# A change to a kernel

A Trainium2 kernel in Tile. Each change is traced through the code before it is run; then its result is given, and at the end why.

## The inputs

From the reference program:

~~~python
D_MODEL = 1024
BATCH = 1
SEQ = 512
DEPTH = 2
HEAD_DIM = 64
D_MIX = D_MODEL
DN_HEADS = 6
DN_WIDTH = DN_HEADS * HEAD_DIM
FX_HEADS = 6
FX_WIDTH = FX_HEADS * HEAD_DIM
POOL_GROUPS = 4
POOL_WIDTH = D_MIX - DN_WIDTH - FX_WIDTH
POOL_GROUP_DIM = POOL_WIDTH // POOL_GROUPS
POOL_WINDOWS = (2, 4, 8, 16)
CONV_WIDTH = 4
DN_CHUNK = 64
FX_BLOCK = 128
D_FF = 2816
N_EXPERTS = 8
TOP_K = 2
D_FF_EXPERT = 1536
N_DENSE = (DEPTH + 1) // 2
N_MOE = DEPTH // 2
EPS = 1e-6
N_IN = 4 * DN_WIDTH + 2 * DN_HEADS + 3 * FX_WIDTH + FX_HEADS + POOL_WIDTH
F32 = jnp.float32
DEPTH_2 = 1
CHUNK = 64
N_MEM = 256
A_HEADS = 8
A_HEAD_DIM = 64
A_WIDTH = A_HEADS * A_HEAD_DIM
DECAY_LORA = 64
AAA_LORA = 64
GATE_LORA = 128
LNX_EPS = 64e-5
B_BLOCKS = 8
B_WIDTH = 512
B_BLOCK_DIM = B_WIDTH // B_BLOCKS
B_CONV = 4
LRU_C = 8.0
X_HEADS = 4
X_HEAD_DIM = D_MODEL // X_HEADS
FFN_CONV = 3
NORM_EPS = 1e-6
RWKV_COLS = 3 * A_WIDTH + DECAY_LORA + AAA_LORA + GATE_LORA
_drawn_inputs = setup_inputs
def setup_inputs(seed=0):
    out = dict(first_inputs(seed))
    for name, value in second_inputs(seed + 1).items():
        if name != "x":
            out[name + "_2"] = value
    return out
def setup_inputs(seed=0):
    import zlib
    import numpy as np
    out = dict(_drawn_inputs(seed))
    spreads = {}
    factors = {'fx_qnorm': 3.849,
     'fx_knorm': 3.444,
     'b_in_2': 2.725,
     'k_k_2': 8.0,
     'k_a_2': 3.254,
     'lnx_g_2': 4.09,
     'lnx_b_2': 8.0,
     'conv_b_b_2': 3.892,
     'b_rg_a_2': 8.0,
     'b_rg_x_2': 8.0,
     'norm_x_g_2': 8.0,
     'norm_mem_g_2': 7.849,
     'ffn_conv_b_2': 33.618,
     'norm_ffn_g_2': 8.0}
    for name, (base, spread) in spreads.items():
        noise = np.random.default_rng([zlib.crc32(name.encode()), seed]).standard_normal(out[name].shape)
        drawn = base * np.exp(spread * noise) if base else spread * noise
        out[name] = __import__('jax').numpy.asarray(drawn.astype(out[name].dtype))
    for name, factor in factors.items():
        out[name] = (out[name] * factor).astype(out[name].dtype)
    return out
~~~

## The kernel

This version passes the check below. Parts that the changes do not touch are left out, as marked.

~~~python
import numpy as np
from contextlib import ExitStack
import concourse.bass as bass
import concourse.tile as tile
import concourse.bacc as bacc
from concourse import mybir
from concourse.bass_utils import run_bass_kernel_spmd
F32 = mybir.dt.float32
F32R = mybir.dt.float32r
I32 = mybir.dt.int32
U32 = mybir.dt.uint32
AF = mybir.ActivationFunctionType
ALU = mybir.AluOpType
AX = mybir.AxisListType.X
PSUM = bass.MemoryType.PSUM
DRAM = bass.MemoryType.DRAM
D, T, NM = 1024, 512, 256
DFF, DFE, NE = 2816, 1536, 8
CAP, CB = 160, 128
NEG = -1.0e30
EPS = 1e-6
EG = ((0, 8), (8, 12))
FG = ((0, 8), (8, 16), (16, 22))
def _blk(w, m=128):
    k, n = w.shape
    return np.ascontiguousarray(w.reshape(k // 128, 128, n // m, m).transpose(2, 1, 0, 3))
def _col(v):
    return np.ascontiguousarray(np.asarray(v).reshape(-1, 128).T)
def _consts():
    p = np.arange(128)
    c = {}
    c["ident"] = np.eye(128)
    same = (p[:, None] // 64) == (p[None, :] // 64)
    c["tri64"] = same & (p[:, None] <= p[None, :])
# ... lines 35 to 63 left out
CO, CA = _consts()
class Pack:
    def __init__(self):
        self.off, self.cols, self.n = {}, [], 0
    def add(self, name, a):
        a = np.asarray(a)
        assert a.shape[0] == 128 and a.ndim == 2, (name, a.shape)
        self.off[name] = (self.n, a.shape[1])
        self.n += a.shape[1]
        self.cols.append(a)
    def done(self):
        return np.ascontiguousarray(np.concatenate(self.cols, 1))
def prep_mixer(i, l, out, pk):
    w = np.asarray(i["w_in"])[l]
    qkvz, a, b, fx, f, pl = (w[:, :1536], w[:, 1536:1542], w[:, 1542:1548], w[:, 1548:2700],
                             w[:, 2700:2706], w[:, 2706:])
    out[f"wq{l}"] = _blk(np.concatenate([qkvz, pl], 1))
    fv = np.concatenate([fx[:, 768:], a, b, f], 1)
    fk4 = lambda m: np.ascontiguousarray(m.reshape(2, 4, 128, m.shape[1]).transpose(0, 2, 1, 3))
    fk = lambda m: np.ascontiguousarray(m.reshape(4, 2, 128, m.shape[1]).transpose(0, 2, 1, 3))
    out[f"wfv{l}"] = fk(fv)
    out[f"wfx{l}"] = np.stack([fk4(np.concatenate([fx[:, 128 * j:128 * j + 128],
                                                   fx[:, 384 + 128 * j:512 + 128 * j]], 1)) for j in range(3)])
    wo = np.asarray(i["w_out"])[l]
    out[f"wo_a{l}"] = _blk(wo[384:])
    out[f"wo_b{l}"] = _blk(wo[:384])
    P = f"L{l}."
    pk.add(P + "n1", _col(np.asarray(i["norm1"])[l]))
# ... lines 92 to 95 left out
    pk.add(P + "on", np.tile(np.asarray(i["dn_onorm"])[l], 2)[:, None])
# ... lines 97 to 104 left out
def prep_ffn0(i, out):
    out["f_gu"] = np.ascontiguousarray(np.stack([_blk(np.asarray(i["ffn_gate"])[0]),
                                                 _blk(np.asarray(i["ffn_up"])[0])], 1))
    dn = np.asarray(i["ffn_down"])[0]
    for g, (a, b) in enumerate(FG):
        out[f"f_dn{g}"] = _blk(dn[a * 128:b * 128])
def prep_moe(i, out):
    g, u, d = (np.asarray(i["moe_" + n])[0] for n in ("gate", "up", "down"))
    out["e_gu"] = np.ascontiguousarray(np.stack([np.stack([_blk(g[e]), _blk(u[e])], 1) for e in range(NE)]))
    for k, (a, b) in enumerate(EG):
        out[f"e_dn{k}"] = np.ascontiguousarray(np.stack([_blk(d[e][a * 128:b * 128]) for e in range(NE)]))
    gu = np.stack([g.reshape(NE, 8, 128, 2, 768), u.reshape(NE, 8, 128, 2, 768)], 4)
    out["s_gu"] = np.ascontiguousarray(gu.transpose(0, 3, 1, 2, 4, 5)).reshape(NE, 2, 8, 128, 1536)
    out["s_dn"] = np.ascontiguousarray(d.reshape(NE, 12, 128, D))
    out["router"] = np.ascontiguousarray(np.asarray(i["router"])[0].reshape(8, 128, NE).transpose(1, 0, 2))
def prep_b2(i, out, pk):
    g = lambda n: np.asarray(i[n + "_2"])[0]
    P = "B."
# ... lines 123 to 152 left out
def now(g):
    try:
        while True:
            next(g)
    except StopIteration as e:
        return e.value
# ... lines 159 to 161 left out
    def __init__(self, banks):
        self.t, self.n, self.q = 0.0, 0, []
        self.banks = {k: [0.0] * v for k, v in banks.items()}
        self.ev = {}
    def event(self, *k):
        return self.ev.setdefault(k, Event())
    def set(self, lat, *k):
        self.event(*k).t = self.t + lat
    def rel(self, tag, lat=1.0):
        self.banks.setdefault(tag, []).append(self.t + lat)
    def add(self, gen, rank=0):
        self.n += 1
        self.q.append([rank, self.n, gen, 0.0])
    def _ready(self, f):
        w = f[3]
        if isinstance(w, Event):
            return w.t
        if isinstance(w, str):
            b = self.banks[w]
            return min(b) if b else None
        return w
# ... lines 183 to 200 left out
    def __init__(self, nc):
        self.nc, self.F = nc, None
    def _cost(self, r):
        n = int(np.prod(r.shape[1:]))
        if self.F:
            self.F.t += max(n * (4 if r.dtype == F32 else 1) / 2400.0, 0.054)
    def matmul(self, o, l, r, **k):
        self._cost(r)
        return self.nc.tensor.matmul(o, l, r, **k)
    def transpose(self, o, a, i):
        self._cost(i)
        return self.nc.tensor.transpose(o, a, i)
class Net:
    def __init__(self, tc, es, A, po):
        self.tc, self.nc, self.A, self.po = tc, tc.nc, A, po
        self.pe = Tensor(tc.nc)
        self.F = Fibers({})
        pool = lambda n, b, **k: es.enter_context(tc.tile_pool(name=n, bufs=b, **k))
        self.C = pool("c", 1)
        self.W = pool("w", 2)
        self.P = pool("p", 2, space=PSUM)
        self.D = pool("d", 1, space=DRAM)
        nc = self.nc
        self.cst = self.C.tile([128, CA.shape[1]], F32, name="cst")
        nc.scalar.dma_start(self.cst, A["consts"])
        self.epst = {}
    def load_x(self, src):
        self.X = []
        for c in range(8):
            x = self.t("X", "h")
            self.nc.sync.dma_start(x, src[:, c])
            self.X.append(x)
    def spill_x(self):
        d = self.D.tile([128, 8, T], F32, name="xd", tag="xd", bufs=2)
        for c in range(8):
            self.nc.gpsimd.dma_start(d[:, c], self.X[c])
        return d
    def after(self, later, earlier):
        self.tc.add_manual_dep(later.ins, earlier.ins.name,
                               mybir.DependencyInfo(mybir.DependencyClass.NoSync, mybir.DependencyReason.DATA),
                               reason="order")
    def const(self, n):
        o, w = CO[n]
        return self.cst[:, o:o + w]
    def p(self, n, c=None):
        o, w = self.po[n]
        return self.par[:, o:o + w] if c is None else self.par[:, o + c:o + c + 1]
    def bias(self, v):
        if v not in self.epst:
            t = self.C.tile([128, 1], F32, name=f"eps{len(self.epst)}")
            self.nc.vector.memset(t, v)
            self.epst[v] = t
        return self.epst[v]
    def scope(self, bufs):
        self.BUFS = bufs
        es = ExitStack()
        self.M = es.enter_context(self.tc.tile_pool(name="m", bufs=1))
        a = self.A["params2" if "SV" in bufs else "params1"]
        self.par = self.M.tile([128, a.shape[1]], F32, name="par")
        self.nc.scalar.dma_start(self.par, a)
        return es
    B1 = {"x": 16, "h": 16, "z": 8, "t": 5, "u": 3, "g": 4, "q": 6, "B": 2}
    BM = {"h": 8, "t": 3, "u": 3, "rw": 4, "wh": 2, "wl": 2, "xa": 2, "xb": 2, "xh": 2, "xl": 2, "xs": 2,
          "hid": 2, "sg": 2, "hs": 2, "th": 2, "tl": 2, "tsec": 2, "y": 2, "ys": 1}
    B2 = {"x": 16, "h": 12, "t": 5, "u": 3, "q": 6, "MQ": 4, "G": 4, "SV": 1}
    def t(self, name, tag="t", shape=(128, T), dt=F32, bufs=None):
        return self.M.tile(list(shape), dt, name=name, tag=tag, bufs=bufs or self.BUFS.get(tag, 1))
    def sm(self, name, n):
        return self.M.tile([128, n], F32, name=name, tag="s_" + name, bufs=1)
    def ps(self, name="pm", shape=(128, T)):
        return self.P.tile(list(shape), F32, name=name, tag=name, bufs={"pm": 2, "pf": 3, "px": 3}[name])
    def split(self, src, name, tag="x", scale=None):
        nc = self.nc
        hi = self.t(name + "h", tag, dt=F32R)
        lo = self.t(name + "l", {"h": "z"}.get(tag, tag), dt=F32R)
        if scale is None:
            nc.scalar.activation(hi, src, AF.Copy)
            nc.vector.tensor_tensor(lo, src, hi.bitcast(F32), op=ALU.subtract)
        else:
            nc.scalar.activation(hi, src, AF.Copy, scale=scale)
            nc.vector.scalar_tensor_tensor(lo, src, scale, hi.bitcast(F32), op0=ALU.mult, op1=ALU.subtract)
        return hi, lo
    def split2(self, src, hi, lo):
        self.nc.scalar.activation(hi, src, AF.Copy)
        self.nc.vector.tensor_tensor(lo, src, hi.bitcast(F32), op=ALU.subtract)
        return hi, lo
    def hid_tiles(self, n):
        if "SV" not in self.BUFS:
            return [(self.t("hidh", "h", dt=F32R), self.t("hidl", "z", dt=F32R)) for _ in range(n)]
        lo = self.t("hidl", "SV", (128, 8, T), F32R)
        hi = [self.t("hidh", "G", (128, 4, T), F32R) for _ in range(2)]
        return [(hi[k // 4][:, k % 4], lo[:, k]) for k in range(n)]
    def wload(self, src, dims, eng=None):
        nc = self.nc
        n = int(np.prod(dims))
        raw = self.W.tile([128, 1024], F32, name="raw")[:, :n]
        hi = self.W.tile([128, 1024], F32R, name="whi")[:, :n]
        nc.sync.dma_start(raw, src)
        nc.scalar.activation(hi, raw, AF.Copy)
        lo = self.W.tile([128, 1024], F32R, name="wlo")[:, :n]
# ... lines 301 to 306 left out
    def acc(self, ps, ops, first=True, last=True, skip=False):
        n = len(ops)
        for j, (l, r) in enumerate(ops):
            self.pe.matmul(ps, l, r, start=first and j == 0, stop=last and j == n - 1,
                                  skip_group_check=skip)
    def mm3(self, ps, trip, first=True, last=True):
        ops = []
        for (wh, wl, ah, al) in trip:
            ops += [(wh, ah), (wh, al), (wl, ah)]
        self.acc(ps, ops, first, last)
    def lin(self, ps, w, acts, first=True, last=True):
        self.mm3(ps, [(w[0][:, k], w[1][:, k], a[0], a[1]) for k, a in enumerate(acts)], first, last)
    def norm_split(self, g):
        nc = self.nc
        acc = self.t("nacc")
        acts = []
        for c in range(8):
            acts.append(self.split(self.X[c], "xs", "x", g[:, c:c + 1]))
            if c == 0:
                nc.scalar.activation(acc, self.X[c], AF.Square)
            else:
                sq = self.t("nsq")
                nc.scalar.activation(sq, self.X[c], AF.Square)
                nc.vector.tensor_tensor(acc, acc, sq, op=ALU.add)
        return acts, acc
    def rstd(self, acc, n=D, eps=EPS, tag="pm"):
        return now(self.rstd_(acc, n, eps, tag))
    def rstd_(self, acc, n=D, eps=EPS, tag="px", done=lambda r: None):
        nc = self.nc
        w = acc.shape[-1] // 128
        yield tag
        ps = self.ps(tag)
        for i in range(w):
            self.pe.matmul(ps[:, i:i + 1], acc[:, 128 * i:128 * i + 128], self.const("ones")[:, 0:1],
                           start=True, stop=True)
        r = self.C.tile([128, 4], F32, name="rtm", tag="rtm", bufs=2)[:, :w]
        nc.scalar.activation(r, ps[:, :w], AF.Sqrt, scale=1.0 / n, bias=self.bias(eps))
        nc.vector.reciprocal(r, r)
        self.F.rel(tag, 0.8)
        done(r)
        dg = self.t("rdg")[:, :128 * w]
        for i in range(w):
            nc.vector.tensor_scalar(dg[:, 128 * i:128 * i + 128], self.const("ident"), r[:, i:i + 1], None,
                                    op0=ALU.mult)
        yield 3.0
        yield tag
        pb = self.ps(tag)[:, :128 * w]
        self.pe.matmul(pb, self.const("ones"), dg, start=True, stop=True)
        R = self.t("Rbc", "R", bufs=1)[:, :128 * w]
        nc.scalar.activation(R, pb, AF.Copy)
        self.F.rel(tag, 1.0)
        return R, r
    def tinv(self, nj, B):
        nc, c32 = self.nc, self.const
        NU = 8 * nj
# ... lines 362 to 376 left out
        for i in range(1, 16):
            pr = self.t("ipr")[:, :2 * i * i].rearrange("p (t k j) -> p t k j", t=2, k=i)
            A_ = lv(Lt, i * 32, [[528, 2], [0, i], [1, i]])
            T_ = lv(Tl, 0, [[528, 2], [1, i], [32, i]])
# ... lines 381 to 388 left out
        F = self.F
        yield 16.0
        for j in range(nj):
            yield "px"
            psY = self.ps("px", (128, 8, 32))
# ... lines 394 to 398 left out
            Y = self.t("Y5", shape=(128, 8, 32), tag="t")
# ... lines 400 to 404 left out
            psT = self.ps("px", (128, 2, 8, 32))
# ... lines 406 to 416 left out
        for j in range(nj):
            yield "px"
            psY = self.ps("px", (128, 8, 32))
# ... lines 420 to 423 left out
            Y = self.t("Y6", shape=(128, 8, 32), tag="t")
# ... lines 425 to 430 left out
            psU = self.ps("px", (128, 8, 32))
# ... lines 432 to 443 left out
    def tok_T(self, src, shift=0):
        nc = self.nc
        ps = self.ps("px", (128, 8, 64))
        idt = self.const("ident")
        for c in range(8):
            for q in (0, 64):
                o = (q + shift) % 128
                self.pe.matmul(ps[o:o + 64, c], src[q:q + 64, 64 * c:64 * c + 64], idt[q:q + 64, q:q + 64],
                                 start=True, stop=True)
        return ps
# ... lines 454 to 458 left out
        nc.scalar.activation(e, ab, AF.Exp, scale=-1.0)
        nc.vector.tensor_scalar(u, e, 1.0, None, op0=ALU.add)
        nc.scalar.activation(l, u, AF.Ln)
        nc.vector.tensor_scalar(d, u, -1.0, None, op0=ALU.add)
        nc.vector.tensor_tensor(d, e, d, op=ALU.subtract)
        nc.vector.reciprocal(u, u)
        nc.vector.tensor_tensor(d, d, u, op=ALU.mult)
        nc.vector.tensor_tensor(l, l, d, op=ALU.add)
        nc.vector.scalar_tensor_tensor(l, z, 0.0, l, op0=ALU.max, op1=ALU.add)
        return l
    def tm_group(self, src, kb, w, acts, outs, shared=False, eng=None):
        nb = 8 // kb
        for b in range(nb):
            hi, lo = self.wload(src[b], (kb, w), eng)
            for n in range(len(outs)):
                ns = slice(128 * n, 128 * n + 128)
                ops = []
                for kk in range(kb):
                    ah, al = acts[kb * b + kk]
                    ops += [(ah[:, ns], hi[:, kk]), (ah[:, ns], lo[:, kk]), (al[:, ns], hi[:, kk])]
                self.acc(outs[n], ops, b == 0 and not (shared and n % 2), b == nb - 1, shared)
    def stream(self, specs):
        specs, ahead = iter(specs), []
        def load():
            for a in specs:
                ahead.append(self.wload(*a))
                break
        def get():
            w = ahead.pop(0)
            load()
            return w
        load()
        return get
    def glin(self, ps, w, acts, first=True, last=True):
        n = len(acts)
        for k, a in enumerate(acts):
            self.mm3(ps, [(w[0][:, k], w[1][:, k], a[0], a[1])], first and k == 0, last and k == n - 1)
            yield 0
    def mixer(self, l):
        nc, A, L = self.nc, self.A, f"L{l}."
        F = self.F = self.pe.F = Fibers({"pm": 2, "pf": 3, "px": 3})
        on, done, rel = F.event, F.set, F.rel
        acts, acc = self.norm_split(self.p(L + "n1"))
        xd = self.spill_x()
        ident, bones, tri64 = self.const("ident"), self.const("bones"), self.const("tri64")
        g = {}
        cx = lambda a: a.rearrange("p (c x) -> p c x", c=8)
        tt, ts, stt, act = (nc.vector.tensor_tensor, nc.vector.tensor_scalar, nc.vector.scalar_tensor_tensor,
                            nc.scalar.activation)
        s24 = lambda n: self.sm(n, 24).rearrange("p (j c) -> p j c", j=3)
        bc = lambda a: a[:, :, None].to_broadcast([128, 8, 64])
        bx = lambda a: a[:, None, :].to_broadcast([128, 8, 64])
        flat = lambda a: a.rearrange("p k m -> p (k m)")
        fv = self.t("fv", "fv", (128, 4, 384), bufs=1)
        gt = self.sm("gt", 72).rearrange("p (n g) -> p n g", n=4)
        rk, br, ekd, lst, hb, nbe, qe, ssk, oss = (s24(n) for n in ("rk", "br", "ekd", "lst", "hb", "nbe", "qe", "ssk",
                                                                   "oss"))
        ssqt = self.sm("ssqt", 24).rearrange("p (j n h) -> p j n h", j=3, n=4)
        nck = self.sm("nck", 24).rearrange("p (n h) -> p n h", n=4)
        fg = self.sm("fg", 2)
        ts(fg[:, 0:1], self.p(L + "fq"), 0.125, None, op0=ALU.mult)
        nc.vector.memset(fg[64:128, 0:1], 1.0)
        nc.vector.tensor_copy(fg[:, 1:2], self.p(L + "fk"))
        hon = self.sm("hon", 1)
        ts(hon, self.p(L + "on"), 0.5, None, op0=ALU.mult)
        idr, car = self.causal_r()
        tri_x = self.state_tri()
        kF, KQ, kT, qd, MQ = ([None] * 3 for _ in range(5))
        BV = self.t("BV", "B", (128, 3, 8, 64))
        oT = self.t("oT", "B", (128, 3, 8, 64))
        xt, fo, zs, py, dn = [None] * 3, [None] * 3, [], [], []
        def silu2(y, out, tag="t"):
            th = self.t("th", tag)
            act(th, y, AF.Tanh, scale=0.5)
            if len(out.shape) == 3:
                th, y = cx(th), cx(y)
            stt(out, th, 1.0, y, op0=ALU.add, op1=ALU.mult)
        def conv(m, ps, out):
            raw, y = self.t("raw"), self.t("cy")
            tt(raw, ps, g["R"], op=ALU.mult)
            act(y, raw, AF.Copy, scale=self.p(L + "cv3", m))
            for s in range(1, 4):
                stt(y[:, s:], raw[:, :T - s], self.p(L + f"cv{3 - s}", m), y[:, s:], op0=ALU.mult, op1=ALU.add)
            silu2(y, out)
        def rstd():
            yield on("acc")
            def got(r):
                g["rT"] = r
                done(1.5, "rT")
            g["R"], _ = yield from self.rstd_(acc, done=got)
            done(1.0, "R")
        def dense():
            wq, wfv, wfx = A[f"wq{l}"], A[f"wfv{l}"], A[f"wfx{l}"]
            pool = nc.gpsimd
            specs = [(flat(wfv[b]), (2, 402)) for b in range(4)]
            order = [3, 4, 5, 0, 1, 2, 6, 7, 8]
            specs += [(flat(wq[m]), (8, 128), pool) for m in order]
            specs += [(flat(wfx[j, b]), (4, 256), pool) for j in range(3) for b in range(2)]
            specs += [(flat(wq[m]), (8, 128), pool) for m in (12, 13, 9, 10, 11)]
            specs += [(flat(A[f"wo_a{l}"][m]), (5, 128)) for m in range(8)]
            specs += [(flat(A[f"wo_b{l}"][m]), (3, 128)) for m in range(8)]
            get = self.stream(specs)
            pv = []
            for tag in ("pf", "pf", "pf", "px"):
                yield tag
                pv.append(self.ps(tag)[:, :402])
            yield from self.tm(2, get, acts, pv, at=lambda b, n: (b, n) == (3, 0) and done(1.5, "acc"))
            g["pv"] = pv
            done(0.2, "pv")
            for m in order:
                yield "pm"
                ps = self.ps("pm")
                yield from self.glin(ps, get(), acts)
                yield on("R")
                if m < 3:
                    KQ[m] = self.t("KQ", "q", (128, 8, 2, 64))
                    conv(m, ps, KQ[m][:, :, 1, :])
                else:
                    k = self.t("kF" if m < 6 else "vF", "h")
                    conv(m, ps, k)
                    if m < 6:
                        kF[m - 3] = k
                    else:
# ... lines 582 to 584 left out
            for j in range(3):
                tag = ("pm", "pf", "pm")[j]
                pq = []
                for _ in range(2):
                    yield tag
                    pq.append(self.ps(tag, (128, 2, 2, 2, 64)))
                yield from self.tm(4, get, acts, [pq[n // 2][:, n % 2].rearrange("p s h d -> p (s h d)")
                                                  for n in range(4)], True)
                xt[j] = x = self.t("fxt", "fxt", (128, 4, 2, 2, 65), bufs=3)
                ms = self.t("fms", "fms", (128, 4, 2, 2), bufs=3)
                for n in range(4):
# ... lines 596 to 601 left out
                    nc.vector.tensor_reduce(ms[:, n], sq, axis=AX, op=ALU.add)
                act(ms, ms, AF.Sqrt, scale=1.0 / 64, bias=self.bias(EPS))
                nc.vector.reciprocal(ms, ms)
                for n in range(4):
# ... lines 606 to 610 left out
            for j in range(2):
                yield "pm"
                ps = self.ps("pm")
                yield from self.glin(ps, get(), acts)
                x = self.t("pxx", "u")
                tt(x, ps, g["R"], op=ALU.mult)
# ... lines 617 to 620 left out
            for j in range(3):
                yield "pm"
                ps = self.ps("pm")
                yield from self.glin(ps, get(), acts)
                raw = self.t("zraw", "u")
                tt(raw, ps, g["R"], op=ALU.mult)
# ... lines 627 to 647 left out
            for a in (cat, dn):
                if a is dn:
                    yield on("dn")
                for m in range(8):
                    yield "pm"
                    ps = self.ps("pm")
                    yield from self.glin(ps, get(), a)
                    tt(self.X[m], self.X[m], ps, op=ALU.add)
                    rel("pm", 0.9)
        def to_h(psg, qi, lm, src):
            for cc in range(2):
                for hh in range(2):
                    r, o = slice(64 * cc, 64 * cc + 64), slice(64 * hh, 64 * hh + 64)
                    self.pe.matmul(psg[o, qi, :, cc::2], lm[:, r], src(hh), start=True, stop=True)
        def gates():
            yield on("rT")
            yield on("pv")
            for n in range(4):
                ts(gt[:, n], g["pv"][n][:, 384:402], g["rT"][:, n:n + 1], None, op0=ALU.mult)
                act(fv[:, n], g["pv"][n][:, :384], AF.Copy, scale=g["rT"][:, n:n + 1])
                rel(("pf", "pf", "pf", "px")[n], 0.8 + 0.5 * n)
# ... lines 669 to 671 left out
            tt(z[:, :, 6:12], gt[:, :, 12:18], gb[:, None, 6:12].to_broadcast([128, 4, 6]), op=ALU.add)
            ts(z[:, :, 6:12], z[:, :, 6:12], -1.0, None, op0=ALU.mult)
            sp = self.softplus(z.rearrange("p n g -> p (n g)"), 48, "gs").rearrange("p (n g) -> p n g", n=4)
            ea = self.sm("ea", 6)
# ... lines 676 to 678 left out
            act(gq[:, 1], gt[:, :, 6:12], AF.Tanh, scale=0.5)
            ts(gq[:, 1], gq[:, 1], 0.5, 0.5, op0=ALU.mult, op1=ALU.add)
            pre = self.sm("fpre", 24).rearrange("p (n h) -> p n h", n=4)
            nc.vector.memset(pre[:, 0], 0.0)
# ... lines 683 to 686 left out
            psg = self.ps("px", (128, 4, 3, 8))
            for qi, (lm, s) in enumerate(((ident, 0), (tri64, 0), (bones, 0), (ident, 1))):
                to_h(psg, qi, lm, lambda hh: gq[:, s, :, hh::2].rearrange("p n j -> p j n"))
            gh = self.sm("gh", 96).rearrange("p (q j c) -> p q j c", q=4, j=3)
            nc.vector.tensor_copy(gh, psg)
# ... lines 692 to 699 left out
            psc = self.ps("px", (128, 4, 6))
# ... lines 701 to 704 left out
        def keys():
# ... lines 706 to 716 left out
            b_h = g["b"]
            act(rk, ssk, AF.Sqrt, bias=self.bias(4 * EPS))
            nc.vector.reciprocal(rk, rk)
            tt(br, b_h, rk, op=ALU.mult)
# ... lines 721 to 731 left out
                psG = self.ps("px", (128, 8, 64))
# ... lines 733 to 743 left out
        def intra():
            for j in range(3):
# ... lines 746 to 751 left out
                psB = self.ps("px", (128, 8, 64))
# ... lines 753 to 759 left out
                ssq = self.ps("px", (128, 4, 2))
                for n in range(4):
                    self.pe.matmul(ssq[:, n], sq[:, 128 * n:128 * n + 128], self.const("hsel"), start=True, stop=True)
                nc.vector.tensor_copy(ssqt[:, j], ssq)
                rel("px", 0.5)
                yield on("dd", j)
                qd[j] = e = self.t("qd", "h")
                nc.gpsimd.tensor_tensor(cx(e), KQ[j][:, :, 1, :], cx(g["eG", j]), op=ALU.mult)
                MQ[j] = mq = self.t("MQ", "q", (128, 8, 2, 64))
                for half in range(2):
                    yield "px"
                    psM = self.ps("px", (128, 4, 2, 64))
                    for c4 in range(4):
                        c = 4 * half + c4
                        for q in (0, 64):
                            self.pe.matmul(psM[q:q + 64, c4], kF[j][q:q + 64, 64 * c:64 * c + 64],
                                           KQ[j][q:q + 64, c], start=True, stop=True)
                    s4 = slice(4 * half, 4 * half + 4)
                    tt(mq[:, s4], psM, cx(g["dd", j])[:, s4, None, :].to_broadcast([128, 4, 2, 64]), op=ALU.mult)
                    rel("px", 1.0)
            Bm = lambda j, r, c, s: MQ[j][r, c, 0, s]
            Bm.halves = (slice(0, 128),)
            yield 1.0
            g["U"] = yield from self.tinv(3, Bm)
            done(0.8, "U")
        def values():
            for j in range(3):
                yield on("rk")
                yield on("c", 6 + j)
                yield "px"
                psV = self.tok_T(g["v", j])
                tt(BV[:, j], psV, bc(hb[:, j]), op=ALU.mult)
                rel("px", 0.9)
            psq_t = yield "px"
            psq = self.ps("px", (128, 1, 3, 8))
            to_h(psq, 0, ident, lambda hh: ssqt[:, :, :, hh])
            ts(qe, psq[:, 0], 64.0 * EPS, 256.0 * EPS * EPS, op0=ALU.mult, op1=ALU.add)
            rel("px", 0.5)
            done(0.5, "BV")
        def scan():
            yield on("U")
            yield on("BV")
            U, S = g["U"], None
            sc = lambda n, t, b: self.t(n, t, (128, 3, 64), bufs=b)
            w = lambda a, c: a[:, :, c:c + 1].to_broadcast([128, 3, 64])
            for c in range(8):
                cs = slice(64 * c, 64 * c + 64)
                if c == 0:
                    Xc = BV[:, :, 0]
                else:
                    yield "px"
                    psX = self.ps("px", (128, 3, 64))
                    for j in range(3):
                        for q in (0, 64):
                            self.pe.matmul(psX[q:q + 64, j], kF[j][q:q + 64, cs], S[q:q + 64, j],
                                           start=True, stop=True)
                    Xc = sc("Xc", "sc", 1)
                    tt(Xc, psX, w(nbe, c), op=ALU.mult)
                    tt(Xc, Xc, BV[:, :, c], op=ALU.add)
# ... lines 819 to 821 left out
                psV = self.ps("px", (128, 3, 64))
# ... lines 823 to 834 left out
                    psS = self.ps("px", (128, 3, 64))
# ... lines 836 to 848 left out
                psO = self.ps("px", (128, 3, 64))
# ... lines 850 to 857 left out
                S = Sn
            done(0.0, "scan")
            for j in range(3):
                sq = self.t("hsq")
                act(cx(sq), oT[:, j], AF.Square)
                nc.vector.tensor_reduce(oss[:, j], cx(sq), axis=AX, op=ALU.add)
            stt(oss, oss, 1.0 / 64, qe, op0=ALU.mult, op1=ALU.add)
            act(oss, oss, AF.Sqrt)
            nc.vector.reciprocal(oss, oss)
            yield 4.0
            yield on("z")
            for j in range(3):
# ... lines 870 to 872 left out
                ps = self.ps("px", (128, 8, 64))
                for c in range(8):
                    for q in (0, 64):
                        r = slice(q, q + 64)
                        self.pe.matmul(ps[r, c], oT[r, j, c], ident[r, r], start=True, stop=True)
                o = self.t("on")
                stt(cx(o), ps, hon, cx(zs[j]), op0=ALU.mult, op1=ALU.mult)
# ... lines 880 to 883 left out
        def heads():
            yield on("U")
            for h in range(6):
                j, hh = h // 2, h % 2
                yield on("xt", j)
                if h > 1:
                    yield on("S", h - 2, 3)
                fs[h] = []
                for s in range(2):
                    yield "pf"
                    ps = self.ps("pf")
                    for n in range(4):
                        self.pe.transpose(ps[0:65, 128 * n:128 * n + 128], xt[j][:, n, s, hh], ident)
                    f = self.t("fF", "g")
                    act(f[0:65], ps[0:65], AF.Copy, scale=fg[0:65, s:s + 1])
# ... lines 899 to 901 left out
        def attend(k):
            for u in range(k, 24, 3):
                h, i = u // 4, u % 4
                j, hh = h // 2, h % 2
                yield on("fs", h)
                if u:
                    yield on("S", (u - 1) // 4, (u - 1) % 4)
                if (hh, i) == (0, 0):
                    fo[j] = self.t("fo", "z")
                q, kk = fs[h]
                N = 128 * (i + 1)
# ... lines 913 to 919 left out
                P = self.t("fP", "q", (128, 2, T))[:, 0]
                act(P[:, :N], ps[:, :N], AF.Exp, bias=nm[:, 0:1], accum_out=nm[:, 1:2])
                nc.vector.reciprocal(nm[:, 2:3], nm[:, 1:2])
                ts(P[:, :N], P[:, :N], nm[:, 2:3], None, op0=ALU.mult)
                yield 1.6 + 0.4 * (i + 1)
                for jj in range(i + 1):
                    self.pe.transpose(ps[:, 128 * jj:128 * jj + 128], P[:, 128 * jj:128 * jj + 128], ident)
                act(P[:, :N], ps[:, :N], AF.Copy)
                yield 0.4 + 0.12 * (i + 1)
                r = slice(64 * hh, 64 * hh + 64)
                for jj in range(i + 1):
                    self.pe.matmul(ps[r, 0:128], fv[:, jj, 64 * h:64 * h + 64],
                                   P[:, 128 * jj:128 * jj + 128], start=jj == 0, stop=jj == i)
                act(fo[j][r, 128 * i:N], ps[r, 0:128], AF.Copy)
                rel("pf", 0.5)
                if (hh, i) == (1, 3):
                    done(0.5, "fo", j)
        for rank, gen in enumerate((rstd(), gates(), scan(), intra(), keys(), decay(), values())):
# ... lines 938 to 944 left out
        self.pe.F = None
    def tm(self, kb, get, acts, outs, shared=False, at=lambda b, n: None):
        nb = 8 // kb
        for b in range(nb):
            hi, lo = get()
            for n in range(len(outs)):
                ns = slice(128 * n, 128 * n + 128)
# ... lines 952 to 958 left out
    def state_tri(self):
        if not hasattr(self, "_trix"):
            nc = self.nc
            t = self.M.tile([128, 2, 64], F32, name="trix", bufs=1)
            for k, n in enumerate(("tri64", "ident")):
                m = self.const(n)
                nc.vector.tensor_tensor(t[:, k], m[:, 0:64], m[:, 64:128], op=ALU.add)
            self._trix = (t[:, 0], t[:, 1])
        return self._trix
# ... lines 968 to 986 left out
    def causal_r(self):
        if not hasattr(self, "_cr"):
            t = self.M.tile([128, 2, 128], F32R, name="car", bufs=1)
            self.nc.vector.tensor_copy(t[:, 0], self.const("ident"))
            self.nc.vector.tensor_copy(t[:, 1], self.const("causal"))
            self._cr = (t[:, 0], t[:, 1])
        return self._cr
    def swiglu(self, f, pg, pu, R):
        nc = self.nc
        tg, tu, sg = self.t("tg"), self.t("tu"), self.t("sg")
        nc.vector.tensor_tensor(tg, pg, R, op=ALU.mult)
        nc.scalar.activation(sg, tg, AF.Silu)
        nc.vector.tensor_tensor(tu, pu, R, op=ALU.mult)
        nc.vector.tensor_tensor(tu, tu, sg, op=ALU.mult)
        return tu
    def ffn(self, gu, dns, g, groups, act=None):
        nc = self.nc
        acts, acc = self.norm_split(g)
        R = None
        for gi, (a, b) in enumerate(groups):
            hid = []
            hs = self.hid_tiles(b - a)
            for f in range(a, b):
                pp = []
                for s in range(2):
# ... lines 1012 to 1015 left out
                    if R is None:
                        R, _ = self.rstd(acc)
# ... lines 1018 to 1024 left out
    def mix2(self):
        nc, A = self.nc, self.A
        ident, bones = self.const("ident"), self.const("bones")
        acts, acc = self.norm_split(self.p("B.n1"))
        xd = self.spill_x()
# ... lines 1030 to 1032 left out
        hv = (slice(0, 64), slice(64, 128))
        stt, ts, tt, act = (nc.vector.scalar_tensor_tensor, nc.vector.tensor_scalar, nc.vector.tensor_tensor,
                            nc.scalar.activation)
        M_, A_, S_ = ALU.mult, ALU.add, ALU.subtract
        def proj(m):
            w = self.wload(wi[m].rearrange("p k m -> p (k m)"), (8, 128))
            ps = self.ps("pm")
            self.lin(ps, w, acts)
            if "R" not in st:
                st["R"] = self.rstd(acc)[0]
            return ps
        def scaled(m):
            ps = proj(m)
            o = self.t("pr", "u")
            tt(o, ps, st["R"], op=M_)
            return o
        small, used = self.M.tile([128, 112], F32, name="b2small", bufs=1), [0]
        def pc(n, w):
            used[0] += w
            return small[:, used[0] - w:used[0]]
        omu, mub = pc("omu", 14), pc("mub", 14)
        ts(omu, self.p("B.mu"), -1.0, 1.0, op0=M_, op1=A_)
        tt(mub, self.p("B.mu"), self.p("B.bi")[:, 0:14], op=M_)
        hw0, ha0, hka, oka, hga, hgx = (pc(n, 4) for n in ("hw0", "ha0", "hka", "oka", "hga", "hgx"))
        for o, n in ((hw0, "w0"), (ha0, "a0"), (hka, "ka"), (hga, "ga"), (hgx, "gx")):
            ts(o, self.p("B." + n), 0.5, None, op0=M_)
        ts(oka, hka, -1.0, 1.0, op0=M_, op1=A_)
        hbi = pc("hbi", 16)
        ts(hbi, self.p("B.bi")[:, 22:38], 0.5, None, op0=M_)
        def shifted(m, o):
            pr = scaled(m)
            act(o, pr, AF.Identity, scale=omu[:, m:m + 1], bias=self.p("B.bi", m))
            stt(o[:, 1:], pr[:, :-1], self.p("B.mu", m), o[:, 1:], op0=M_, op1=A_)
            tt(o[:, 0:1], o[:, 0:1], mub[:, m:m + 1], op=S_)
            return o
        rg = self.t("rg", "lw", (128, 2, 4, 64))
        nc.scalar.dma_start(rg, A["b_rg"])
        c1, mc1, cb2 = pc("c1", 4), pc("mc1", 4), pc("cb2", 4)
        ts(c1, self.p("B.lam"), -1.0, None, op0=M_)
        spl = self.softplus(c1, 4, "lr")
        ts(c1, spl, 4.0, None, op0=M_)
        ts(mc1, spl, -4.0, None, op0=M_)
        tt(cb2, self.p("B.cw3"), self.p("B.bi")[:, 14:18], op=M_)
        tt(cb2, cb2, self.p("B.cb"), op=A_)
# ... lines 1077 to 1084 left out
            psg = [self.ps("px"), self.ps("px")]
# ... lines 1086 to 1110 left out
        md = self.D.tile([128, 8, T], F32, name="md")
# ... lines 1112 to 1134 left out
        act(pg, pg, AF.Tanh, scale=0.5)
        ts(pg, pg, 0.5, 0.5, op0=M_, op1=A_)
        rr = self.t("rr", "R2")
        act(rr, ssq, AF.Sqrt)
        ts(rr, rr, 1e-12, None, op0=ALU.max)
        nc.vector.reciprocal(rr, rr)
        G, MQ, bkT = [], [], []
        SV = self.t("SV", "SV", (128, 8, 2, 4, 64))
        LC = pc("LC", 32).rearrange("p (j c) -> p j c", j=4)
# ... lines 1144 to 1146 left out
        vd = self.D.tile([128, 4, T], F32, name="vd")
        m2 = self.const("m2").rearrange("p (y i) -> p y i", y=2)[:, None].to_broadcast([128, 4, 2, 64])
        q2 = lambda n: self.t(n, "q", (128, 2, T))
        for j in range(4):
            rv = q2("rv")
            r, v = shifted(j, rv[:, 0]), shifted(8 + j, rv[:, 1])
            psW, psA = self.ps("px"), self.ps("px")
# ... lines 1154 to 1158 left out
            act(ta, psA, AF.Tanh, scale=0.5, bias=ha0[:, j:j + 1])
            ts(s1, s1, 1.0, None, op0=A_)
            nc.vector.tensor_tensor_scan(sc, cm, s1, 0.0, M_, A_)
            EE = q2("EE")
# ... lines 1163 to 1166 left out
            psR = self.ps("px")
# ... lines 1168 to 1181 left out
            for h in range(2):
                p = hv[h]
                stt(g[p, :, h, 0, 1:], cx(kn)[p, :, 1:], -1.0, cx(Ep)[p, :, :63], op0=M_, op1=M_)
                ts(g[p, :, h, 0, 0], cx(kn)[p, :, 0], -1.0, None, op0=M_)
                tt(g[p, :, h, 1], cx(r)[p], cx(Ep)[p], op=M_)
            psV = self.tok_T(v, 64)
# ... lines 1188 to 1192 left out
            psb = self.ps("px")
# ... lines 1194 to 1201 left out
                    ps = self.ps("px", (128, 4, 2, 64))
# ... lines 1203 to 1214 left out
            for h in range(2):
                psT = self.ps("px", (128, 8, 64))
                for c in range(8):
                    for b in range(2):
                        o = hv[h] if b == 0 else hv[1 - h]
                        self.pe.matmul(psT[o, c], bk[hv[h], b, 64 * c:64 * c + 64], ident[hv[h], hv[h]],
                                         start=True, stop=True)
                bt = self.t("bkT", "h", (128, 8, 64))
# ... lines 1223 to 1228 left out
        U = now(self.tinv(4, Bm))
# ... lines 1230 to 1232 left out
            psX = self.ps("px", (128, 4, 64))
# ... lines 1234 to 1243 left out
            psS = self.ps("px", (128, 4, 64))
# ... lines 1245 to 1250 left out
                psZ = self.ps("px", (128, 4, 64))
# ... lines 1252 to 1271 left out
        td = self.D.tile([128, 8, T], F32, name="td")
# ... lines 1273 to 1287 left out
            psm = self.ps("px")
# ... lines 1289 to 1301 left out
            psR, psG = self.ps("px"), self.ps("px")
# ... lines 1303 to 1325 left out
    def route(self, g):
# ... lines 1327 to 1332 left out
        ps = self.ps("px")
# ... lines 1334 to 1337 left out
        pt = self.ps("px")[:, :32].rearrange("p (n e) -> p n e", n=4)
        for n in range(4):
            self.pe.transpose(pt[:, n], lf[0:8, 128 * n:128 * n + 128], self.const("ident")[0:8, 0:8])
        s4 = lambda n: self.sm(n, 32).rearrange("p (n e) -> p n e", n=4)
        lg, sel, gates = s4("rlg"), s4("rsel"), s4("rgate")
# ... lines 1343 to 1364 left out
    def moe_init(self):
        nc = self.nc
        self.xe = self.D.tile([NE * CAP + 1024, D], F32, name="xe")
        self.ye = self.D.tile([NE * CAP, D], F32, name="ye")
        self.flag = self.C.tile([1, 1], I32, name="flag")
        with self.tc.tile_pool(name="zero", bufs=1) as zp:
            z = zp.tile([128, D], F32, name="zero")
            nc.gpsimd.memset(z, 0.0)
            for r in range(NE * CAP // 128):
                nc.gpsimd.dma_start(self.xe[128 * r:128 * r + 128], z)
    def squares(self):
        nc = self.nc
        acc = self.t("nacc")
        for c in range(8):
            if c == 0:
                nc.scalar.activation(acc, self.X[c], AF.Square)
            else:
                sq = self.t("nsq")
                nc.scalar.activation(sq, self.X[c], AF.Square)
                nc.vector.tensor_tensor(acc, acc, sq, op=ALU.add)
        return acc
    def moe(self, g, xin):
        nc, A = self.nc, self.A
        ident = self.const("ident")
        tt, ts, act = nc.vector.tensor_tensor, nc.vector.tensor_scalar, nc.scalar.activation
        M_ = ALU.mult
        xe = self.xe
# ... lines 1392 to 1398 left out
        psc = self.ps("px")
# ... lines 1400 to 1402 left out
        pst = self.ps("px")[:, :8]
        self.pe.matmul(pst, self.const("ones"), tot, start=True, stop=True)
        fl = self.sm("mfl", 2)
        nc.vector.tensor_reduce(fl[:, 0:1], pst, axis=AX, op=ALU.max)
        ts(fl[:, 1:2], fl[:, 0:1], float(CAP), None, op0=ALU.is_gt)
        nc.vector.tensor_copy(self.flag, fl[0:1, 1:2])
        st = self.sm("mst", 96).rearrange("p (q n e) -> p q n e", q=3, n=4)
# ... lines 1410 to 1433 left out
        idx = self.M.tile([128, 2, 2, 4], I32, name="idx", bufs=1)
# ... lines 1435 to 1445 left out
                ps = self.ps("px")
# ... lines 1447 to 1455 left out
        def fetch(e):
            xa, xb = self.t("xa", "xa", (128, D)), self.t("xb", "xb", (128, D))
            nc.scalar.dma_start(xa, xe[e * CAP:e * CAP + 128])
            nc.scalar.dma_start(xb[0:32], xe[e * CAP + 128:e * CAP + 160])
            return xa, xb
# ... lines 1461 to 1465 left out
                ps = self.ps("px", (128, 4, 128))
# ... lines 1467 to 1470 left out
            ps = self.ps("px", (128, 8, 32))
# ... lines 1472 to 1475 left out
        def weights(src, n):
            raw = self.t("raw", "rw", (128, 1536))[:, :n]
            hi, lo = (self.t(k, k, (128, 1536), F32R)[:, :n] for k in ("wh", "wl"))
            nc.sync.dma_start(raw, src)
            act(hi, raw, AF.Copy)
            tt(lo, raw, hi.bitcast(F32), op=ALU.subtract)
            return raw, hi, lo
        def block(ps, sec, a, w, n, first, last):
            raw, hi, lo = w
            ah, al, as_ = a
            for b, p in enumerate(ps):
                s = slice(n * b, n * b + n)
                self.pe.matmul(p, ah, hi[:, s], start=first, stop=False)
                self.pe.matmul(p, ah, lo[:, s], start=False, stop=False)
                self.pe.matmul(p, al, hi[:, s], start=False, stop=last)
            q = n * len(ps) // 4
            for b in range(4):
                self.pe.matmul(sec[32 * b:32 * b + 32], as_, raw[:, q * b:q * b + q], start=first, stop=last,
                                 tile_position=(0, 32 * b), skip_group_check=True)
# ... lines 1495 to 1515 left out
                ps = self.ps("px", (128, 3, 128))
# ... lines 1517 to 1521 left out
            ps = self.ps("px", (128, 3, 64))
# ... lines 1523 to 1526 left out
        def hid_T():
            return (self.t("th", "th", (128, 12, 128), F32R), self.t("tl", "tl", (128, 12, 128), F32R),
                    self.t("tsec", "tsec", (128, 2, 2, 3, 32)))
# ... lines 1530 to 1532 left out
            py, sec = [self.ps("px") for _ in range(2)], self.ps("px")[:, :256]
# ... lines 1534 to 1547 left out
        for e in range(NE):
# ... lines 1549 to 1552 left out
            T_ = hid_T()
# ... lines 1554 to 1570 left out
                ps = self.ps("px")
# ... lines 1572 to 1577 left out
    def moe_dense(self, g):
        nc, A = self.nc, self.A
# ... lines 1580 to 1583 left out
        for e in range(NE):
            dg = self.t("rdg")
            for n in range(4):
                nc.vector.tensor_scalar(dg[:, 128 * n:128 * n + 128], self.const("ident"), gates[:, n, e:e + 1], None,
                                        op0=ALU.mult)
            pb = self.ps("px")
            self.pe.matmul(pb, self.const("ones"), dg, start=True, stop=True)
            GR = self.t("GR", "g")
# ... lines 1592 to 1613 left out
    def add_lin(self, wd, acts):
        nc = self.nc
        for m in range(8):
            w = self.wload(wd[m].rearrange("p k m -> p (k m)"), (8, 128))
            ps = self.ps("pm")
            self.lin(ps, w, acts)
            nc.vector.tensor_tensor(self.X[m], self.X[m], ps, op=ALU.add)
    def mem_kv(self):
        nc, A = self.nc, self.A
# ... lines 1623 to 1636 left out
        K = [self.t("cK", "MQ", (128, 4, NM)) for _ in range(2)]
        V = [self.t("cV", "MQ", (128, D)) for _ in range(2)]
# ... lines 1639 to 1649 left out
    def cross(self):
        nc, A = self.nc, self.A
        ident = self.const("ident")
        K, V = self.mem_kv()
# ... lines 1654 to 1656 left out
        for m in range(8):
# ... lines 1658 to 1660 left out
            if R is None:
                R, _ = self.rstd(acc)
# ... lines 1663 to 1666 left out
        for h in range(4):
            PT = self.t("PT", "q", (128, 2, T))
            for n in range(4):
                ns = slice(128 * n, 128 * n + 128)
                ps = self.ps("px")[:, :NM]
# ... lines 1672 to 1675 left out
                P = self.t("cP")[:, :NM]
# ... lines 1677 to 1692 left out
        nc, A = self.nc, self.A
        def act(f, pg, pu, R):
            pr, y = self.t("tg"), self.t("cy")
            nc.vector.tensor_tensor(pr, pg, R, op=ALU.mult)
            nc.scalar.activation(y, pr, AF.Identity, scale=self.p("B.fw2", f), bias=self.p("B.fb", f))
            for s in range(1, 3):
                nc.vector.scalar_tensor_tensor(y[:, s:], pr[:, :T - s], self.p(f"B.fw{2 - s}", f), y[:, s:],
                                               op0=ALU.mult, op1=ALU.add)
            nc.scalar.activation(y, y, AF.Gelu_apprx_tanh)
            tu = self.t("tu")
            nc.vector.tensor_tensor(tu, pu, R, op=ALU.mult)
            nc.vector.tensor_tensor(tu, tu, y, op=ALU.mult)
            return tu
        self.ffn(A["b_gu"], [A[f"b_dn{k}"] for k in range(3)], self.p("B.nf"), FG, act)
    def final(self, out):
        nc, g = self.nc, self.p("B.nfin")
        acc = self.squares()
        R, _ = self.rstd(acc)
        for c in range(8):
            o = self.t("out")
            nc.vector.scalar_tensor_tensor(o, self.X[c], g[:, c:c + 1], R, op0=ALU.mult, op1=ALU.mult)
            nc.sync.dma_start(out[:, c], o)
def prep(i):
    arr, pk, pk2 = {}, Pack(), Pack()
    for l in range(2):
        prep_mixer(i, l, arr, pk)
    prep_ffn0(i, arr)
    prep_moe(i, arr)
    prep_b2(i, arr, pk2)
    arr["consts"], arr["params1"], arr["params2"] = CA, pk.done(), pk2.done()
    return arr, {**pk.off, **pk2.off}
def program(N, parts, x, out):
    A, nc, tc = N.A, N.nc, N.tc
# ... lines 1726 to 1739 left out
    if "e1" in parts:
        xout = N.D.tile([128, 8, T], F32, name="xmoe")
# ... lines 1742 to 1764 left out
PARTS = ("m0", "f0", "m1", "e1", "r", "c", "g", "n")
def kernel(**inputs):
# ... lines 1767 to 1769 left out
    A = {n: nc.dram_tensor(f"in_{n}_dram", a.shape, mybir.dt.from_np(a.dtype), kind="ExternalInput").ap()
         for n, a in arr.items()}
    out = nc.dram_tensor("out_0_dram", [128, 8, T], F32, kind="ExternalOutput").ap()
# ... lines 1773 to 1779 left out
~~~

## The check

Each version is built for the chip and then run in the instruction-level simulator with its race detector on. The run must end, and the outputs must be finite and agree with the reference within bounds. A version can fail by a data race, a semaphore race, a deadlock, NaN or inf, wrong values, a read of memory that it has not written, or a refusal by the build. The simulator fills memory that was never written with NaN and refuses most reads of bytes that still belong to an earlier tile. Tile gives a tile its slot at its first write; tiles of one tag take their slots in the order in which the code first writes them, while other ready work may be reordered; a deadlock over slots is found when the kernel is built. The race detector takes semaphore waits and drains, with what follows from them, as order. Queue order serves between TensorE's matmuls and transposes, except in the row-tile case below; on another engine it does not order a compute instruction's write after an earlier compute instruction's read, whatever the distance. It also counts as data races, when nothing orders them, two engines on one PSUM bank and 32-partition quadrant, reads included; two matmuls from different row tiles of one tiling mode into one bank and quadrant; and two Pool instructions in which different Q7 cores both read or both write the same 16 partitions, the cores being counted from each operand's start partition. A wait on an engine's compute instruction covers its earlier compute instructions. Most reads of SBUF or PSUM bytes last written under another tensor's name are refused, padding included.

## Change 1, to the kernel above

~~~diff
--- before.py
+++ after.py
@@ -477,6 +477,8 @@
                     ah, al = acts[kb * b + kk]
                     ops += [(ah[:, ns], hi[:, kk]), (ah[:, ns], lo[:, kk]), (al[:, ns], hi[:, kk])]
                 self.acc(outs[n], ops, b == 0 and not (shared and n % 2), b == nb - 1, shared)
+    def flat(self, a):
+        return a.rearrange("p k m -> p (k m)")
     def stream(self, specs):
         specs, ahead = iter(specs), []
         def load():
@@ -498,6 +500,16 @@
         nc, A, L = self.nc, self.A, f"L{l}."
         F = self.F = self.pe.F = Fibers({"pm": 2, "pf": 3, "px": 3})
         on, done, rel = F.event, F.set, F.rel
+        wq, wfv, wfx = A[f"wq{l}"], A[f"wfv{l}"], A[f"wfx{l}"]
+        pool = nc.gpsimd
+        specs = [(self.flat(wfv[b]), (2, 402)) for b in range(4)]
+        order = [3, 4, 5, 6, 7, 8, 0, 1, 2]
+        specs += [(self.flat(wq[m]), (8, 128), pool) for m in order]
+        specs += [(self.flat(wfx[j, b]), (4, 256), pool) for j in range(3) for b in range(2)]
+        specs += [(self.flat(wq[m]), (8, 128), pool) for m in (12, 13, 9, 10, 11)]
+        specs += [(self.flat(A[f"wo_a{l}"][m]), (5, 128)) for m in range(8)]
+        specs += [(self.flat(A[f"wo_b{l}"][m]), (3, 128)) for m in range(8)]
+        get = self.stream(specs)
         acts, acc = self.norm_split(self.p(L + "n1"))
         xd = self.spill_x()
         ident, bones, tri64 = self.const("ident"), self.const("bones"), self.const("tri64")
@@ -508,7 +520,6 @@
         s24 = lambda n: self.sm(n, 24).rearrange("p (j c) -> p j c", j=3)
         bc = lambda a: a[:, :, None].to_broadcast([128, 8, 64])
         bx = lambda a: a[:, None, :].to_broadcast([128, 8, 64])
-        flat = lambda a: a.rearrange("p k m -> p (k m)")
         fv = self.t("fv", "fv", (128, 4, 384), bufs=1)
         gt = self.sm("gt", 72).rearrange("p (n g) -> p n g", n=4)
         rk, br, ekd, lst, hb, nbe, qe, ssk, oss = (s24(n) for n in ("rk", "br", "ekd", "lst", "hb", "nbe", "qe", "ssk",
@@ -548,16 +559,6 @@
             g["R"], _ = yield from self.rstd_(acc, done=got)
             done(1.0, "R")
         def dense():
-            wq, wfv, wfx = A[f"wq{l}"], A[f"wfv{l}"], A[f"wfx{l}"]
-            pool = nc.gpsimd
-            specs = [(flat(wfv[b]), (2, 402)) for b in range(4)]
-            order = [3, 4, 5, 0, 1, 2, 6, 7, 8]
-            specs += [(flat(wq[m]), (8, 128), pool) for m in order]
-            specs += [(flat(wfx[j, b]), (4, 256), pool) for j in range(3) for b in range(2)]
-            specs += [(flat(wq[m]), (8, 128), pool) for m in (12, 13, 9, 10, 11)]
-            specs += [(flat(A[f"wo_a{l}"][m]), (5, 128)) for m in range(8)]
-            specs += [(flat(A[f"wo_b{l}"][m]), (3, 128)) for m in range(8)]
-            get = self.stream(specs)
             pv = []
             for tag in ("pf", "pf", "pf", "px"):
                 yield tag
~~~

### Trace

1. The hunks, in order.
 - A new method `Net.flat(self, a)` makes the `"p k m -> p (k m)"` view.
 - At the head of `mixer`, `wq, wfv, wfx`, `pool`, `specs`, `order` and `get = self.stream(specs)` now stand before `norm_split` and `spill_x`. `order` becomes `[3, 4, 5, 6, 7, 8, 0, 1, 2]`. The W tags `raw`, `whi`, `wlo` are touched earlier.
 - The local lambda `flat` goes.
 - The same block leaves `dense`, where `order` was `[3, 4, 5, 0, 1, 2, 6, 7, 8]`. The first-write order of `kF`/`vF` (tag `h`) and `KQ` (tag `q`) changes.

2. The view. `wfv[b]` has shape (128, 2, 402), `wq[m]` (128, 8, 128), `wfx[j, b]` (128, 4, 256); the wo slices are (128, 5, 128) and (128, 3, 128). All are three-dimensional, so the method gives what the lambda gave. Row sizes are 804, 1024, 1024, 640 and 384, all within the 1024 of `wload`. The printed uses of `flat` in `mixer` are only those that moved; left-out lines of `mixer` cannot be searched.

3. Names in the closure. `dense` still uses `get`, `order` and `acts`. `get` and `order` are now locals of `mixer`, bound before the generator runs. No printed line rebinds them. `A` and `L` are bound on the line before the block.

4. Does the early load upset the W slots? `stream` calls `load()` once, so one `wload` is traced before the norm: one `raw`, one `whi`, one `wlo`, of two slots each. Each `get()` pops one and loads the next, so at most two are live, as before. The load depends on DRAM weights alone and not on `acts`; nothing in `norm_split` or `spill_x` waits for a W slot. Tags `x`, `z` and `t` are disjoint from W. Lines 301 to 306 are left out, but the load's arguments are the same. This closes at `def load(): for a in specs: ... break`.

5. Do weights and consumers still pair up? `specs` takes wq in `order`, and `for m in order` consumes it in the same order. First trip m=3, fourth m=6 instead of 0, last m=2. The branch `if m < 3` picks `KQ`, `m < 6` picks `kF`, else v. The pairing holds and `kF[m - 3]`, `KQ[m]` index correctly.

6. Slots of `h`: 16 in `B1`. X takes 8 until `norm_split` and `spill_x` have read it, then `kF` 3, `vF` 3 and `qd` 3. Before, `qd` of early groups could precede some `vF`; now all `vF` are first. The third `qd` may need a slot that a `vF` or another tile gives up. The readers of `vF` are `self.tok_T(g["v", j])` in `values`, needing `rk` and `hb`, not `qd`. No cycle is visible; `decay` and `keys` may use the tag in left-out lines. Not settled further than that.

7. Tag `q`: 6 slots, `KQ` 3 then `MQ` 3; `rv` and `EE` belong to the other scope. `KQ` is still made before the `MQ` of its group. No change in count.

8. Which waits lean on the old order of q and v? The fibers are traced by a cost model, so the code order of cross-fiber writes and reads rests on `yield on(...)`. `values` is printed whole: for each j it has `yield on("rk")`, `yield on("c", 6 + j)`, `yield "px"`, then `psV` and `BV[:, j]`. After the loop comes `psq_t = yield "px"`, then `to_h(psq, 0, ident, lambda hh: ssqt[:, :, :, hh])`. Between the loop and that read there is a wait for a `px` bank only.

9. Who writes `ssqt`? The only printed writer is `intra`: `nc.vector.tensor_copy(ssqt[:, j], ssq)` for j = 0, 1, 2, where `ssq` comes from `sq`. The name, and the `qe` built from it with the scan's output norm, mark it as the squared sum of the query, so `sq` comes from `KQ[j][:, :, 1, :]`. The lines forming it (746 to 759) are partly left out, but the same trip also reads `KQ[j]` for `qd` and `psM`. No event marks `ssqt` as complete.

10. Old order by hand. `KQ[0..2]` were convolved in trips 4 to 6, and v in trips 7 to 9. `on("c", 8)` thus came after all three KQ plus three further projections. A projection is 8 × 3 matmuls of 512 columns, priced at 512/2400 = 0.213 each, about 5.1. So `intra` had about 15 of model time after `KQ[2]` to write the three `ssqt` slices before `values` could get past j = 2. The order of v after q was the unwritten guard.

11. New order by hand. Trips 1 to 3 give `kF[0..2]`, trips 4 to 6 give v[0..2], trips 7 to 9 give `KQ[0..2]`. `on("c", 8)` is met after trip 6. At that point no `KQ` exists: trip 7 still has 5.1 of matmuls, trip 9 ends about 15 later.

12. Can something else hold `values` back? `rk` is computed in `keys` from `ssk` and `b`; those rest on `kF` (trips 1 to 3) and the gates, which need `rT` and `pv`, both done before trip 1 ends or near it. v takes another 15 after `kF[2]`, so `rk` has time to be set. The exact `done` of `rk` is left out. `px` has three banks, each freed in about a unit, and `intra`, stalled for `KQ`, takes none. `dense` yields at each `glin` step, so the runner can switch to `values`. BV for j = 0 and 1 is likely ready by about the end of trip 6; then j = 2 remains. The read of `ssqt` is then traced during trip 7.

13. Consequence. At that read none of `ssqt[:, 0]`, `[:, 1]`, `[:, 2]` has been written in the traced order. Tile derives dependencies from the access history, so a write traced later becomes a write after the read, not its source. The tile `s_ssqt` has bufs=1 and gets its slot at its first write, which comes later. The matmuls of `to_h` therefore read bytes nobody wrote under that name. `ts(qe, psq[:, 0], ...)` carries them to `oss` and the output norm. If simulated through, NaN would spread; the refusal of the read comes earlier.

14. Other places. `scan` waits on `U` and `BV`; `U` comes from `intra`, so its data from `KQ` are ordered. `conv` and `silu2` do not change.

15. Weighing. The moved weight load and the renamed view look harmless. The reordering removes the only thing that put `ssqt`'s writers before `values`' read. The gap of about 15 model units makes the wrong trace order nearly certain; the left-out runner and `done` lines leave a little doubt. The forecast is a read of memory never written, with NaN as the second form and a build refusal as a third.

Verdict before the run: it reads memory that it has not written, or goes out of bounds (chance of passing: 7 in 100).

### Result

The version read memory that it had not written, or went out of bounds.

~~~text
RuntimeError: Attempt to read data for sbuf tensor ssqt_189 (id: 56) accessed memory that's uninitialized
~~~

## Trying a fix

Steps 9 to 13 found it: `ssqt_189` is the tile that `values` reads through `to_h` before `intra` has copied any `ssqt[:, j]`. The `order` line set it off; what is missing is an event from those copies, which keeps the new order of v and q.

~~~diff
--- before.py
+++ after.py
@@ -763,4 +763,5 @@
                     self.pe.matmul(ssq[:, n], sq[:, 128 * n:128 * n + 128], self.const("hsel"), start=True, stop=True)
                 nc.vector.tensor_copy(ssqt[:, j], ssq)
+                done(0.5, "ssqt", j)
                 rel("px", 0.5)
                 yield on("dd", j)
@@ -792,4 +793,6 @@
                 tt(BV[:, j], psV, bc(hb[:, j]), op=ALU.mult)
                 rel("px", 0.9)
+            for j in range(3):
+                yield on("ssqt", j)
             psq_t = yield "px"
             psq = self.ps("px", (128, 1, 3, 8))
~~~

The matmuls of `to_h` are now traced after all three copies, so Tile sees each copy as their source. `values` holds no `px` bank while it waits, and no printed wait in `intra` needs `BV`, so no cycle shows. The failing version already got past the build, which speaks for the slots of `h`, `q` and `t`, though later `psq` shifts the `px` order. A second lean on the old order in left-out lines is the remaining risk. Chance of passing: 88 in 100.

The patched version passed the check.

The patched version was not run on a chip. The pass confirms that ordering the three copies before the read removes the refusal. The patch cures the fault: Tile now sees each copy before the read and makes the matmuls wait for it. It gives up no printed part of the change; `scan` already waits on `U`, which `intra` sets later.

## Why change 1 failed

The rule, no read of unwritten memory, is the check's; the missing wait is in the code. Tile tracks dependencies from the traced access history, so a write traced later cannot feed an earlier read.

Before the change the projection order protected these lines: `on("c", 8)` followed trip 9, behind all three `KQ`, though no wait said so.

On a chip (not run) `qe` would be built from stale SBUF bytes and never recomputed, so the output norm would be harmed.

The trace in hindsight. The forecast was right, and by the right cause. Steps 8 to 11 decided it: no wait on `ssqt` in `values`, and `KQ` moved behind v. The recount agrees: 24 matmuls at 512/2400 give about 5.1, three projections about 15. Three details are false. Step 3 puts the binding of `A` and `L` on the line before the block, while two lines stand between. Step 7 counts tag `q` as `KQ` and `MQ` alone, while `attend` also puts `fP` there. Step 12 computes `rk` from `ssk` and `b`, while the printed `act(rk, ssk, AF.Sqrt, bias=self.bias(4 * EPS))` takes `ssk` alone and `b` goes into `br`.

Step 12 guesses when `rk` is set, when `BV` for j = 0 and 1 is ready and that the stalled `intra` takes no `px` bank, since `keys`, `intra` and the runner are partly left out; step 9 infers `sq` from left-out lines. The result settles that the read comes before initialisation, and the patched version bears out that order from the copies was what was missing.

To carry over. When a change reorders work that feeds generators interleaved by a cost model, list for each shared tile which `yield on(...)` puts its writer before its reader; where there is none, the old order may have been the only guard.
